# A change to a kernel

A Trainium2 kernel in Tile. Each change is traced through the code before it is run; then its result is given, and at the end why.

## The inputs

From the reference program:

~~~python
D_MODEL = 1024
BATCH = 1
SEQ = 256
DEPTH = 2
CHUNK = 64
Q_BLOCK = 128
D_MIX = D_MODEL
N_GROUPS = 4
GROUP_WIDTH = D_MIX // N_GROUPS
HEAD_DIM = 64
GROUP_HEADS = GROUP_WIDTH // HEAD_DIM
MLA_Q_LORA = D_MODEL // 4
MLA_KV_LORA = D_MODEL // 8
MLA_NOPE = HEAD_DIM
MLA_ROPE = HEAD_DIM // 2
MLA_V = HEAD_DIM
ROPE_BASE = 10000.0
DIFF_QK = HEAD_DIM // 2
IDX_HEADS = 8
IDX_DIM = 32
TOPK_MAX = 256
CONV_WIDTH = 3
NUM_BUCKETS = 32
MAX_DISTANCE = 128
N_BIAS_HEADS = 2 * GROUP_HEADS + GROUP_HEADS
NORM_EPS = 1e-6
NEG = -1e30
IN_COLS = sum(w for _, w in IN_SPLITS)
GRID_W = 64
CTX_LEN = 256
WIN_H = 8
WIN_W = 16
HD_A = 64
H_A = D_MODEL // 2 // HD_A
H_B = 4
DV_B = D_MODEL // 2 // H_B
DK_B = DV_B // 2
MLSTM_CHUNK = 64
HD_C = 128
H_C = D_MODEL // HD_C
KV_C = max(H_C // 4, 1)
ROPE_THETA = 10000.0
N_EXPERTS = 16
EXP_PER_GROUP = N_EXPERTS // N_GROUPS
TOP_K = 2
D_FF_EXPERT = D_MODEL // 2
N_EVEN = (DEPTH + 1) // 2
N_ODD = DEPTH // 2
D_MIX_2 = H_A * HD_A + H_B * DV_B
def setup_inputs(seed=0):
    out = dict(first_inputs(seed))
    for name, value in second_inputs(seed + 1).items():
        if name != "x":
            out[name + "_2"] = value
    return out
def setup_inputs(seed=0):
    import zlib
    import numpy as np
    out = dict(_drawn_inputs(seed))
    spreads = {}
    factors = {'mla_qa_g': 4.393,
     'mla_kva_g': 2.927,
     'na_q_norm_g_2': 4.927,
     'na_k_norm_g_2': 8.0,
     'na_rpb_2': 64.0,
     'gqa_q_norm_g_2': 8.0,
     'gqa_k_norm_g_2': 7.853}
    for name, (base, spread) in spreads.items():
        noise = np.random.default_rng([zlib.crc32(name.encode()), seed]).standard_normal(out[name].shape)
        drawn = base * np.exp(spread * noise) if base else spread * noise
        out[name] = __import__('jax').numpy.asarray(drawn.astype(out[name].dtype))
    for name, factor in factors.items():
        out[name] = (out[name] * factor).astype(out[name].dtype)
    return out
~~~

## The kernel

This version passes the check below. Parts that the changes do not touch are left out, as marked.

~~~python
import math
from contextlib import ExitStack
import numpy as np
import concourse.bass as bass
import concourse.tile as tile
from concourse import mybir
from concourse._compat import with_exitstack
F32 = mybir.dt.float32
F32R = mybir.dt.float32r
BF16 = mybir.dt.bfloat16
I32 = mybir.dt.int32
AF = mybir.ActivationFunctionType
ALU = mybir.AluOpType
AX = mybir.AxisListType
PSUM = bass.MemoryType.PSUM
DRAM = bass.MemoryType.DRAM
P = 128
D = 1024
S = 256
KD = D // P
EPS = 1e-6
BIG = 1e30
# ... lines 23 to 29 stand in the diff
ORDER0 = ("w", "wh", "wl")
RING = {"w": 3, "wh": 2, "wl": 2}
UW = 256
AHEAD = 1
POOLSPLIT = ()
INV_ROPE16 = np.float32(10000.0) ** (-np.arange(16, dtype=np.float32) / np.float32(16))
INV_ROPE32 = np.float32(10000.0) ** (-np.arange(32, dtype=np.float32) / np.float32(32))
def _bucket_line():
    rel = np.arange(-255, 256)
    n = np.abs(rel)
    nf = np.maximum(n, 8).astype(np.float32)
    large = 8 + (np.log(nf / np.float32(8)) / np.float32(math.log(16.0)) * np.float32(8)).astype(np.int32)
    large = np.minimum(large, 15)
    return np.where(rel > 0, 16, 0) + np.where(n < 8, n, large)
def _constants():
    p = np.arange(P)
    c = {}
    c["ident"] = np.eye(P, dtype=np.float32)
    ang = np.arange(S, dtype=np.float32)[:, None] * INV_ROPE16[None, :]
    cos, sin = np.cos(ang).T, np.sin(ang).T
    cc = np.concatenate([cos, cos], 0)
    ss = np.concatenate([-sin, sin], 0)
    sc = np.float32(-(96 ** -0.5))
    c["qtab"] = np.concatenate([np.ones((64, S)), cc, ss], 0) * sc
    c["ktab"] = np.concatenate([cc, ss, np.ones((64, S))], 0)
    m = np.arange(P)
    sa = np.zeros((P, P))
    for r in range(64):
        sa[r, 64 + r % 32] = 1
        sa[r, 96 + r % 32] = 1
    c["sel_rope"] = sa
    sb = np.zeros((P, P))
    for r in range(32):
        sb[64 + r, m % 32 == r] = 1
    c["sel_idx"] = sb
    oh = np.zeros((P, 512))
    oh[_bucket_line(), np.arange(511)] = -1
    c["flip"] = (p[:, None] + m[None] == 127).astype(np.float32)
    c["nflip64"] = -((p[:, None] // 64 == m[None] // 64) & (p[:, None] % 64 + m[None] % 64 == 63)).astype(np.float32)
    c["gm4"] = (p[:, None] // 32 == np.arange(4)[None]).astype(np.float32)
    c["gm2"] = (p[:, None] // 64 == np.arange(2)[None]).astype(np.float32)
    c["upper"] = (p[:, None] <= m[None]).astype(np.float32)
    c["lower"] = (p[:, None] >= m[None]).astype(np.float32)
    c["supper"] = (p[:, None] < m[None]).astype(np.float32)
    qc = p % 64
    kc = np.arange(64)
    st = np.clip(qc - 8, 0, 48)
    ok = (kc[None] >= st[:, None]) & (kc[None] < st[:, None] + 16)
    c["namask"] = np.where(ok, 0.0, BIG)
    c["rev4"] = np.tile(9.0 - np.arange(4), (P, 1))
    c["rank0"] = np.tile(3.0 - np.arange(16) % 4, (P, 1))
    c["pcol"] = p[:, None].astype(np.float32)
    c["t128"] = np.tile(128.0 * np.arange(4), (P, 1))
    c["iota128"] = np.tile(np.arange(128.0), (P, 1))
    c["iota16"] = np.tile(np.arange(16.0), (P, 1))
    first = ("flip", "qtab", "ktab", "sel_rope", "sel_idx")
    packs = []
    for names in (first, [n for n in c if n not in first]):
        off, o = {}, 0
        for n in names:
            off[n] = (o, c[n].shape[1])
            o += c[n].shape[1]
        packs.append((np.ascontiguousarray(np.concatenate([c[n] for n in names], 1), np.float32), off))
    t = np.arange(S)
    a = np.concatenate([(t // 64).astype(np.float32)[:, None] * INV_ROPE32,
                        (t % 64).astype(np.float32)[:, None] * INV_ROPE32], -1)
    co, si = np.cos(a), np.sin(a)
    rope2 = np.stack([np.concatenate([co, co], 1), np.concatenate([-si, si], 1)], 1)
    rope2 = rope2.reshape(2, P, 2, P).transpose(1, 0, 2, 3)
    return packs, np.ascontiguousarray(rope2, np.float32), np.ascontiguousarray(oh[:32], np.float32)
((FPACK, FOFF), (CPACK, COFF)), ROPE2, ONEHOT = _constants()
IN_SPLITS = (
    ("a_cq", 256), ("a_ckv", 128), ("a_krope", 32), ("a_gate", 256),
    ("b_q", 256), ("b_k", 256), ("b_v", 256), ("b_gate", 256),
    ("c_q", 256), ("c_k", 256), ("c_v", 256),
    ("c_qidx", 256), ("c_kidx", 32), ("c_widx", 8), ("c_gate", 256),
    ("d_b", 256), ("d_c", 256), ("d_h", 256), ("d_gate", 256),
)
_OFF = {}
_o = 0
# ... lines 110 to 155 left out
def _layout(i):
# ... lines 157 to 164 left out
    a["ctx"] = i["ctx_2"][0].reshape(2, P, D).transpose(1, 0, 2)
# ... lines 166 to 190 left out
class Emit:
    def __init__(self, ctx, tc, io, out, dbg):
        self.ctx, self.tc, self.nc, self.io, self.out, self.dbg = ctx, tc, tc.nc, io, out, dbg
# ... lines 194 to 196 left out
    def pool(self, name, bufs=1, space=None, ctx=None, **kw):
        if space is not None:
            kw["space"] = space
        if space is not DRAM:
            kw.setdefault("reuse_waits", "tile")
        return (ctx or self.ctx).enter_context(self.tc.tile_pool(name=name, bufs=bufs, **kw))
    def pools(self, ctx, groups):
        ps = {n: self.pool(n, ctx=ctx) for n in groups}
# ... lines 205 to 337 left out
        for tag, bufs in (("pj", 3), ("lg", 2), ("tp", 2), ("po", 1)):
# ... lines 339 to 373 left out
        buf = self.dram.tile([12, 512], F32, tag="line", name="linebuf")
# ... lines 375 to 408 left out
    def softmax_rows(self, nl, n, bias, pool, tag, bufs=3):
# ... lines 410 to 434 left out
    def first_layer(self, l, pool):
        nc, io, cst = self.nc, self.io, self.cst
        x = self.x
        T = lambda shape, tag, bufs=None, dt=F32: pool.tile(shape, dt, tag=tag, name=tag, **({} if bufs is None else {"bufs": bufs}))
        if l == 1:
            nc.gpsimd.dma_start(self.xc, io["ctx"])
# ... lines 441 to 732 left out
    def first_block(self):
        nc, io = self.nc, self.io
        with ExitStack() as c:
            ada = self.pool("ada", ctx=c)
# ... lines 737 to 815 left out
    def mod_bcast(self, l, which, vec, pool, tag, bufs=None):
        t = pool.tile([P, D], F32, tag=tag, name=tag, **({} if bufs is None else {"bufs": bufs}))
# ... lines 818 to 857 left out
    def even_mixer(self, l):
        nc, io, cst = self.nc, self.io, self.cst
        NT = 4
        with ExitStack() as ctx:
            pool = self.pools(ctx, {"evenA0": ("nqT", "nv"), "evenA": ("mq", "mk", "E0", "E1", "hn", "nv1", "G2"), "evenC": None,
                                    "evenB": ("hT", "hTl", "mv", "ne", "hsq", "hraw")})
            T = lambda shape, tag, bufs=None, dt=F32: pool.tile(shape, dt, tag=tag, name=tag, **({} if bufs is None else {"bufs": bufs}))
# ... lines 865 to 1083 left out
                        nc.scalar.activation(p, ps, AF.Exp, bias=mn, scale=-1.0, accum_out=sm)
                        r = self.sm.tile([P, 1], F32, tag="smr", name="smr", bufs=8)
                        nc.vector.reciprocal(r, sm)
                        nc.vector.tensor_scalar(p, p, r, None, op0=ALU.mult)
                        tp = self.psum("tp", name="ntp")
                        for kt in range(4):
                            self.tr(tp[:, kt * P:(kt + 1) * P], p[:, kt * P:(kt + 1) * P])
                        self.copy(PT[:, :, qt], tp.rearrange("p (a s) -> p a s", a=4))
                    for kt in range(4):
                        self.mm(po[64 * j:64 * j + 64, 256:512], nv[:, kt, (2 * hb + j) * 64:(2 * hb + j + 1) * 64],
                                PT[:, kt].rearrange("p a s -> p (a s)"), kt == 0, kt == 3)
                    PC = T([P, 2, 2, P], f"E{j}")
                    ps = self.psum("lg", name="lgC")
                    p = T([P, 512], "ne", 3)
                    for qt in range(2):
                        s_ = ps[:, qt * S:(qt + 1) * S]
                        self.mm(s_, nqT[:, hb, qt * P:(qt + 1) * P], nkT[:, hb, j, 0:256], True, True)
                        mn = self.sm.tile([P, 1], F32, tag="mn", name="mn", bufs=8)
                        nc.vector.tensor_reduce(mn, s_, axis=AX.X, op=ALU.min)
                        sm = self.sm.tile([P, 1], F32, tag="smx", name="smx", bufs=8)
                        nc.scalar.activation(p[:, qt * S:(qt + 1) * S], s_, AF.Exp, bias=mn, scale=-1.0, accum_out=sm)
                        r = self.sm.tile([P, 1], F32, tag="smr", name="smr", bufs=8)
                        nc.vector.reciprocal(r, sm)
                        nc.vector.tensor_scalar(p[:, qt * S:(qt + 1) * S], p[:, qt * S:(qt + 1) * S], r, None, op0=ALU.mult)
                    tp = self.psum("tp", name="ntp")
                    for kt in range(2):
                        for qt in range(2):
                            self.tr(tp[:, (2 * kt + qt) * P:(2 * kt + qt + 1) * P], p[:, qt * S + kt * P:qt * S + (kt + 1) * P])
                    self.copy(PC, tp.rearrange("p (a b s) -> p a b s", a=2, b=2))
                    for kt in range(2):
                        self.mm(po[64 * j:64 * j + 64, 0:256], nv[:, kt, (2 * hb + j) * 64:(2 * hb + j + 1) * 64],
                                PC[:, kt].rearrange("p a s -> p (a s)"), kt == 0, kt == 1)
                self.copy(yN[:, hp], po)
            na = na_qkv(("nqT", "nkT", "nv"))
            yN = T([P, 4, 512], "mv")
            for hp in range(2):
                na_pair(hp, *na)
            na = na_qkv(("mq", "mk", "nv1"))
            mo = out_gate()
            for hp in range(2, 4):
                na_pair(hp, *na)
            yT = (T([P, KD, 512], "hT", dt=F32R), T([P, KD, 512], "hTl", dt=F32R))
            for hp in range(4):
                self.split(yT[0][:, hp], yT[1][:, hp], yN[:, hp], "gv"[hp % 2])
            for t in range(NT):
                sq = T([P, 4, P], "hsq", 1)
                nc.scalar.activation(sq, hm[:, t], AF.Square, scale=1.0 / math.sqrt(128))
                ss = self.sm.tile([P, 4], F32, tag="mss", name="mss")
                nc.vector.tensor_reduce(ss, sq, axis=AX.X, op=ALU.add)
                r = self.rsqrt(ss, 4, "mn_")
                y = T([P, 4, P], "hraw", 1)
                nc.vector.scalar_tensor_tensor(y, mo[:, t].rearrange("p (h d) -> p h d", h=4), 1.0, hm[:, t],
                                               op0=ALU.add, op1=ALU.mult)
                nc.vector.scalar_tensor_tensor(y, y, 0.5, r.unsqueeze(2).to_broadcast([P, 4, P]), op0=ALU.mult, op1=ALU.mult)
                tp = self.psum("tp", name="ytp")
                for h in range(4):
                    self.tr(tp[:, h * P:(h + 1) * P], y[:, h])
                for h in range(4):
                    hi, lo = (q[:, 4 + h, t * P:(t + 1) * P] for q in yT)
                    self.affine(hi, tp[:, h * P:(h + 1) * P], self.vcol("mln", h), eng="s")
                    nc.vector.scalar_tensor_tensor(lo, tp[:, h * P:(h + 1) * P], self.vcol("mln", h), hi.bitcast(F32),
                                                   op0=ALU.mult, op1=ALU.subtract)
            g1, cg1 = (T([P, D], tag) for tag in ("nqT", "nv"))
            for w_, g in enumerate((g1, cg1)):
                nc.gpsimd.dma_start(g, self.mod[l][w_:w_ + 1, 2 * D:3 * D].to_broadcast([P, D]))
            rwA = self.router_prep(l, pool, "hraw")
            self.out_proj(yT, [(0, self.xc, cg1, 1), (2, self.x, g1, 0)], pool, rwA)
        self.dump("xe", self.x)
        self.dump("xce", self.xc)
    def odd_mixer(self, l):
        nc, io, cst = self.nc, self.io, self.cst
        with ExitStack() as ctx:
            pool = self.pools(ctx, {"oddA": None, "oddB": ("ne", "hsq", "g1", "gPT", "kT", "v", "qT", "rq", "nrq")})
            T = lambda shape, tag, bufs=None, dt=F32: pool.tile(shape, dt, tag=tag, name=tag, **({} if bufs is None else {"bufs": bufs}))
            self.units = self.stream([u for n in ("odd_w", "odd_out") for u in blocks(io[n])])
            def rope(o, n, tt, j=None):
                bc = lambda v, c: tt[:, :, v, None, c].to_broadcast([P, 2, 2, c.stop - c.start])
                nc.vector.tensor_tensor(o, n, bc(0, slice(0, P)), op=ALU.mult)
                s = T([P, 2, 2, P], "ropes", 2)
                for a in range(2):
# ... lines 1164 to 1169 stand in the diff
            G = [G[:, 0], G[:, 1]] + [T([P, D], tag) for tag in ("kT", "v")]
            for t in range(4):
                got = self.fetch(1, t, G[t])
            for t in range(4):
                w, x = t // 2, (self.x, self.xc)[t // 2][:, t % 2]
                g = G[t]
                self.combine(1, t, g, nc.vector)
                self.features1(x, self.rms_diag(x, g, T([P, P], "diag", 2)), hT, A[:, w], B[:, w], S - S * w + P * (t % 2), pool)
            self.dump("xm0", self.x)
            W = self.unit
            rt = T([P, 2, 2, P], "rope2")
            with self.tc.issue_after(got.ins):
                nc.gpsimd.dma_start(rt, io["rope2"])
            gg = T([P, 2, 2, P], "gg")
            with self.tc.issue_after(got.ins):
                nc.gpsimd.dma_start(gg, io["gqa_g"].rearrange("w (a d) -> (w a d)", a=2)[None].to_broadcast([P, 512])
                                    .rearrange("p (w a d) -> p w a d", w=2, a=2))
            tab = []
            for w_ in range(2):
                tt = T([P, 2, 2, P], f"tab{w_}")
                for t in range(2):
                    nc.gpsimd.tensor_tensor(out=tt[:, t], in0=rt[:, t], in1=gg[:, w_], op=ALU.mult)
                tab.append(tt)
            qT = T([P, 8, 256], "qT")
            rq = T([P, 2, 8], "rq")
            nrq = T([P, 2, 8], "nrq")
            for c in range(4):
                ps = self.proj_tok(W(), hT, 2).rearrange("p t (h d) -> p t h d", h=2)
                jk = T([P, 2, 2, P], "hsq")
                ss = self.sm.tile([P, 2, 2], F32, tag="qss", name="qss")
                for t in range(2):
                    for h in range(2):
                        nc.scalar.activation(jk[:, t, h], ps[:, t, h], AF.Square, scale=1.0 / math.sqrt(128),
                                             accum_out=ss[:, t, h:h + 1])
                r = self.rsqrt(ss.rearrange("p t h -> p (t h)"), 4, "qn").rearrange("p (t h) -> p t h", t=2)
                nc.gpsimd.tensor_copy(rq[:, :, 2 * c:2 * c + 2], r)
                nc.gpsimd.tensor_scalar(nrq[:, :, 2 * c:2 * c + 2], r, -1.0, None, op0=ALU.mult)
                q2 = T([P, 2, 2, P], "q2", 2)
                rope(q2, ps, tab[0])
                tp = self.psum("tp", name="qtp")
                for t in range(2):
                    for h in range(2):
                        self.tr(tp[:, (2 * h + t) * P:(2 * h + t + 1) * P], q2[:, t, h])
                nc.scalar.mul(qT[:, 2 * c:2 * c + 2], tp.rearrange("p (h s) -> p h s", h=2), -(128 ** -0.5))
            kT = T([P, 2, 512], "kT")
            v = T([P, 4, 2, P], "v")
            w = W()
            for t in range(0, 4, 2):
                kn = self.head_norm(self.proj_tok(w, hT, t).rearrange("p t c -> p (t c)"), 4, P, pool, "qn")
                kn = kn.rearrange("p (t h) d -> p t h d", t=2)
                k2 = T([P, 2, 2, P], "q2", 2)
                if t == 0:
                    nc.vector.tensor_tensor(k2.rearrange("p t h d -> p (t h) d"), kn.rearrange("p t h d -> p (t h) d"),
                                            gg[:, 1, 0, None].to_broadcast([P, 4, P]), op=ALU.mult)
                else:
                    rope(k2, kn, tab[1])
                tp = self.psum("tp", name="ktp")
                for j in range(2):
                    for h in range(2):
                        self.tr(tp[:, (2 * h + j) * P:(2 * h + j + 1) * P], k2[:, j, h])
                self.copy(kT[:, :, t * P:(t + 2) * P], tp.rearrange("p (h s) -> p h s", h=2))
            w = W()
            for t in range(0, 4, 2):
                self.copy(v[:, t:t + 2].rearrange("p t h d -> p t (h d)"), self.proj_tok(w, hT, t))
            yT = tuple(self.hold[j].tile([P, 8, 256], F32R, tag="wx", name="yT") for j in range(2))
            for h in range(8):
                kv = h // 4
                po = self.psum("po", name="poG")
                PT = T([P, 4, 2, P], "gPT", 2)
                for qt in range(2):
                    ps = self.psum("lg", name="lgG")
                    self.mm(ps, qT[:, h, qt * P:(qt + 1) * P], kT[:, kv], True, True)
                    mn = self.sm.tile([P, 1], F32, tag="mn", name="mn", bufs=8)
                    nc.vector.tensor_reduce(mn, ps, axis=AX.X, op=ALU.min)
                    nc.vector.tensor_mul(mn, mn, rq[:, qt, h:h + 1])
                    e = T([P, 512], "ne", 3)
                    sm = self.sm.tile([P, 1], F32, tag="smx", name="smx", bufs=8)
                    nc.scalar.activation(e, ps, AF.Exp, bias=mn, scale=nrq[:, qt, h:h + 1], accum_out=sm)
                    r = self.sm.tile([P, 1], F32, tag="smr", name="smr", bufs=8)
                    nc.vector.reciprocal(r, sm)
# ... lines 1250 to 1268 left out
    def route(self, l, NT, C, T, keep, table=True):
# ... lines 1270 to 1328 left out
        on = T([P, P], "onB", dt=BF16)
# ... lines 1330 to 1340 left out
        cnti = keep.tile([P, 1], I32, tag="cnti", name="cnti")
        nc.vector.tensor_copy(cnti, cnt)
        sidx = self.sm.tile([P, 2, NT], I32 if table else F32, tag=f"sidx{l}", name="sidx", bufs=1)
        wn = self.sm.tile([P, 2, NT], F32, tag=f"wn{l}", name="wn", bufs=1)
        comb = keep.tile([P, NT, NE], F32, tag="comb", name="comb")
# ... lines 1346 to 1353 left out
        if table:
# ... lines 1355 to 1359 left out
            ohr = T([P, 2 * NT, C], "r_ohr", dt=BF16)
            TT(ohr, cst["iota128"][:, None, :C].to_broadcast([P, 2 * NT, C]),
               rkc.rearrange("p c t -> p (c t)").unsqueeze(2).to_broadcast([P, 2 * NT, C]), ALU.is_equal)
            n = 0
            for j in range(2 * NT):
                for v in (vp, vt):
                    self.mm(pt[:C, :NE], ohr[:, j], v[:, j], n == 0, n == 4 * NT - 1)
                    n += 1
            tab = keep.tile([C, NE], I32, tag="tab", name="tab")
            nc.vector.tensor_copy(tab, pt[:C, :NE])
        pick(pos, cst["iota16"][:, None, None].to_broadcast([P, 2, NT, NE]), "r_t17")
        pick(wn, sc[:, None].to_broadcast([P, 2, NT, NE]), "r_t17")
        nc.vector.scalar_tensor_tensor(pos, pos, float(C), rkc, op0=ALU.mult, op1=ALU.add)
        ov = T([P, 2, NT], "r_ov")
        nc.vector.tensor_scalar(ov, rkc, float(C) - 0.5, 1e6, op0=ALU.is_gt, op1=ALU.mult)
        nc.vector.scalar_tensor_tensor(sidx, ov, float(4 * P if table else 0), pos, op0=ALU.add, op1=ALU.add)
        TT(ws, wn[:, 0], wn[:, 1], ALU.add)
        nc.vector.reciprocal(ws, ws)
        TT(wn, wn, ws[:, None].to_broadcast([P, 2, NT]), ALU.mult)
        for c in range(2):
            t18 = R("r_t19", NE)
            TT(t18, oh[c], wn[:, c].unsqueeze(2).to_broadcast([P, NT, NE]), ALU.mult)
            if c == 0:
                nc.vector.tensor_copy(comb, t18)
            else:
                TT(comb, comb, t18, ALU.add)
        return sidx, wn, comb, cnti, tab, rn
    def moe_dense(self, l, NT, h2, comb, pool, tags, sidx=None, wn=None, yacc=None):
        nc, io, tc = self.nc, self.io, self.tc
        T = lambda shape, tag, bufs=None, dt=F32: pool.tile(shape, dt, tag=tag, name=tag, **({} if bufs is None else {"bufs": bufs}))
        cb = self.dram.tile([4 * NE, P], F32, tag="cbuf", name="cbuf")
        for t in range(NT):
            nc.gpsimd.dma_start(cb[t * NE:(t + 1) * NE].rearrange("e p -> p e"), comb[:, t])
        for t in range(NT):
# ... lines 1394 to 1396 left out
            for kk in range(0, KD, 4):
                tp = self.psum("tp", name="dht")
                for k in range(4):
                    self.tr(tp[:, k * P:(k + 1) * P], h2[:, t, (kk + k) * P:(kk + k + 1) * P])
                nc.vector.tensor_copy(hT[:, kk:kk + 4], tp.rearrange("p (k c) -> p k c", k=4))
            with tc.For_i(0, NE, 1) as e:
                wc = T([P, 1], "dwc")
                nc.sync.dma_start(wc, cb[bass.ds(e + t * NE, 1)].rearrange("o p -> p o"))
                for q in range(4):
# ... lines 1406 to 1410 left out
                    w2 = T([P, D], tags[2], 1 if tags[2] == "dw2" else 2)
# ... lines 1412 to 1418 left out
                    nc.vector.scalar_tensor_tensor(th, th, 1.0, ps[:, :P], op0=ALU.add, op1=ALU.mult)
                    nc.vector.scalar_tensor_tensor(th, th, 0.5, ps[:, P:2 * P], op0=ALU.mult, op1=ALU.mult)
                    tp = self.psum("tp", name="dt")
                    self.tr(tp[:, :P], th)
                    gT = T([P, P], "lgT")
                    nc.vector.tensor_copy(gT, tp[:, :P])
                    for c in range(2):
                        py = self.psum("lg", name="dy")
                        self.mm(py, gT, w2[:, c * 512:(c + 1) * 512], True, True)
                        nc.vector.scalar_tensor_tensor(ya[:, c * 512:(c + 1) * 512], py, wc, ya[:, c * 512:(c + 1) * 512],
                                                       op0=ALU.mult, op1=ALU.add)
            if yacc is None:
                nc.sync.dma_start(self.ybuf[t * P:(t + 1) * P], ya)
        if yacc is not None:
            return
        for c in range(2):
            nc.gpsimd.iota(sidx[:, c], pattern=[[P, NT]], base=0, channel_multiplier=1)
            nc.vector.memset(wn[:, c], 1.0 - c)
    def rows(self, cols, tags):
        out = []
        for j in range(2):
            ps = self.psum(tags[j], name="rows")
            for k in range(4):
                self.mm(ps[:, k * P:(k + 1) * P], cols[:, 4 * j + k:4 * j + k + 1].to_broadcast([P, P]), self.cst["ident"], True, True)
            out.append(ps)
        return out
    def moe_input(self, NT, pool, hpool, rn):
        nc = self.nc
        h2 = hpool.tile([P, NT, D], F32, tag="h2", name="h2")
        for w in range(NT // 2):
            pb = self.rows(self.modc[:, w, 24:32], ("pj", "pj"))
            bt = pool.tile([P, D], F32, tag="modb", name="modb", bufs=2)
            for j in range(2):
                nc.scalar.copy(bt[:, j * 512:(j + 1) * 512], pb[j])
            pa = self.rows(self.ffnA[:, w], ("lg", "lg"))
            for t in range(2 * w, 2 * w + 2):
                x = (self.x, self.xc)[w]
                for j in range(2):
                    js = slice(j * 512, (j + 1) * 512)
                    nc.vector.scalar_tensor_tensor(h2[:, t, js], x[:, t % 2, js], rn[:, t:t + 1], pa[j], op0=ALU.mult, op1=ALU.mult)
                (nc.vector if t % 2 else nc.gpsimd).tensor_add(h2[:, t], h2[:, t], bt)
                yield t, h2
    def overflow(self, cnti, NT, C):
        full = self.nc.values_load(cnti[0:1, 0:1], min_val=0, max_val=2 * NT * P)
        return self.tc.If(full > (C if THRESHOLD is None else THRESHOLD))
    def moe_weights(self, l, rings):
        io = self.io
        slots = [r for r, n in rings for _ in range(n)]
        i = 0
        for e in range(NE):
            ws = []
            for j in range(6):
                pool, tag = slots[i % len(slots)]
                src, shape = (io["w13"][l, e, j], [P, 2, 2, FF]) if j < 4 else (io["w2"][l, e, :, 2 * j - 8:2 * j - 6], [P, 2, D])
                ws.append(self.wload(src, shape, pool, tag))
                i += 1
            w2 = [h[:, k] for h in ws[4:] for k in range(2)]
            yield ws[:4], w2
    def expert_gate(self, ph, n, g):
        nc = self.nc
        nc.scalar.activation(g, ph[0:n], AF.Tanh, scale=0.5)
        nc.vector.scalar_tensor_tensor(g, g, 1.0, ph[0:n], op0=ALU.add, op1=ALU.mult)
        nc.vector.scalar_tensor_tensor(g, g, 0.5, ph[n:2 * n], op0=ALU.mult, op1=ALU.mult)
        return g
    def expert_hidden(self, XT, s0, w13, T):
        ph = self.psum("pj", name="ph")
        for k in range(KD):
            for i in range(2):
                self.mm(ph[64 * i:64 * i + 64], XT[:, k, s0:s0 + 64], w13[k // 2][:, i, k % 2], k == 0, k == KD - 1)
        return self.expert_gate(ph, 64, T([64, 512], "ga", 2))
    def moe_gather(self, l, NT, C):
        nc, io, cst = self.nc, self.io, self.cst
        off = bass.IndirectOffsetOnAxis
        with ExitStack() as ctx:
            keep = self.pool("moek", ctx=ctx)
            rx = [self.pool(f"ringx{i}", ctx=ctx) for i in range(RINGX[0])]
            with ExitStack() as c2:
                pool = self.pool("moep", ctx=c2)
                TP = lambda shape, tag, bufs=None, dt=F32: pool.tile(shape, dt, tag=tag, name=tag, **({} if bufs is None else {"bufs": bufs}))
                sidx, wn, comb, cnti, tab, rn = self.route(l, NT, C, TP, keep)
# ... lines 1499 to 1504 stand in the diff
            wx = lambda ps: tuple(((p, "wx"), 1) for p in ps)
            ring = lambda *tags: tuple(((self.ring, tag), RING[tag]) for tag in tags)
            weights = self.moe_weights(l, wx(rx[:6]) + ring("w") + wx(self.hold) + ring("wh", "wl") + wx(rx[6:] + rz))
            self.sidx, self.wn = sidx, wn
            for e, (w13, w2) in enumerate(weights):
                X = T([C, D], "X", XBUFS)
                nc.gpsimd.indirect_dma_start(out=X[:], out_offset=None, in_=self.hbuf[:],
                                             in_offset=off(ap=tab[:, e:e + 1], axis=0),
                                             bounds_check=NT * P - 1, oob_is_err=False)
                XT = T([P, KD, C], "XT", 2)
                for kk in range(0, KD, 4):
                    tp = self.psum("tp", name="xtp")
                    for k in range(4):
                        self.tr(tp[:, k * C:(k + 1) * C], X[:, (kk + k) * P:(kk + k + 1) * P])
                    self.copy(XT[:, kk:kk + 4], tp[:, :4 * C].rearrange("p (k c) -> p k c", k=4))
                ph, pq = self.psum("pj", name="ph"), self.psum("pj", name="pq")
                for k0 in range(0, KD, KSTEP):
                    for n, c0, c1, out in ((2, 0, 64, ph), (4, 64, 96, pq)):
                        for k in range(k0, k0 + KSTEP):
                            w = w13[k // 2][:, :, k % 2]
                            for i in range(n):
                                m = c1 - c0
                                self.mm(out[m * i:m * i + m, :1024 // n], XT[:, k, c0:c1],
                                        w[:, 2 * i // n, (i % (n // 2)) * 1024 // n:(i % (n // 2) + 1) * 1024 // n], k == 0, k == KD - 1)
                g = self.expert_gate(ph, 64, T([64, 512], "ga", 2))
                gq = self.expert_gate(pq[:, :256], 64, T([64, 256], "gq", 2))
                tp = self.psum("po", name="gtp")
                for f in range(4):
                    self.tr(tp[:, f * 64:(f + 1) * 64], g[:, f * P:(f + 1) * P])
                gT = T([P, 4, C], "gT", 2)
                for f in range(2):
                    self.tr(tp[:, 256 + f * 64:256 + (f + 1) * 64], gq[:, f * P:(f + 1) * P])
                nc.scalar.copy(gT[:, :, 64:96].rearrange("p (a f) c -> p a f c", a=2),
                               tp[:, 256:384].rearrange("p (f a c) -> p a f c", f=2, a=2))
                last = nc.vector.tensor_copy(gT[:, :, 0:64], tp[:, :256].rearrange("p (f c) -> p f c", f=4))
                py = self.psum("lg", name="py")
                for f in range(4):
                    for j in range(2):
                        self.mm(py[64 * j:64 * j + 64], gT[:, f, 0:64], w2[f][:, j * 512:(j + 1) * 512], f == 0, f == 3)
                ysb = T([P, 512], "ysb", 2)
                self.copy(ysb, py, "s")
                r0 = 4 * P + e * C
                nc.scalar.dma_start(self.ybuf[r0:r0 + 64].rearrange("p (j f) -> j p f", j=2), ysb)
                py = self.psum("lg", name="pyq")
                for f in range(4):
                    for j in range(4):
                        self.mm(py[32 * j:32 * j + 32, :256], gT[:, f, 64:96], w2[f][:, j * 256:(j + 1) * 256], f == 0, f == 3)
                ysq = T([P, 256], "ysq", 2)
                self.copy(ysq, py[:, :256], "s")
                nc.scalar.dma_start(self.ybuf[r0 + 64:r0 + 96].rearrange("p (j f) -> j p f", j=4), ysq)
                if e == NE - 2:
                    self.combine_first(l)
            with self.tc.issue_after(last.ins):
                for t in range(NT):
                    self.combine(0, t, self.first[t // 2][:, t % 2], (nc.vector, nc.gpsimd)[t // 2])
    def fetch(self, c, t, G):
        n = 4 * P + (NE - 1 + c) * CAP
        return self.nc.gpsimd.indirect_dma_start(out=G, out_offset=None, in_=self.ybuf[:n],
                                          in_offset=bass.IndirectOffsetOnAxis(ap=self.sidx[:, c, t:t + 1], axis=0),
                                          bounds_check=n - 1, oob_is_err=False)
    def combine(self, c, t, G, eng):
        x = (self.x, self.xc)[t // 2][:, t % 2]
        self.nc.vector.scalar_tensor_tensor(G, G, self.wn[:, c, t:t + 1], self.g2[:, t // 2], op0=ALU.mult, op1=ALU.mult)
        eng.tensor_add(x, x, G)
    def combine_first(self, l):
        nc = self.nc
        self.g2 = self.hold[2].tile([P, 2, D], F32, tag="wx", name="g2")
        self.first = []
        for w in range(2):
            for j, ps in enumerate(self.rows(self.modc[:, w, 40:48], ("pj", "pj"))):
                nc.scalar.copy(self.g2[:, w, j * 512:(j + 1) * 512], ps)
        for w in range(2):
            G = self.hold[w].tile([P, 2, D], F32, tag="wx", name="G0")
            for j in range(2):
                self.fetch(0, 2 * w + j, G[:, j])
            self.first.append(G)
    def moe_onehot(self, l, NT):
        nc, io, cst = self.nc, self.io, self.cst
        C = 64
        with ExitStack() as ctx:
            keep = self.pool("moek", ctx=ctx)
            h2p = self.pool("moeh", ctx=ctx)
            rx = [self.pool(f"ringx{i}", ctx=ctx) for i in range(RINGX[1])]
            with ExitStack() as c2:
                pool = self.pool("moep", ctx=c2)
                TP = lambda shape, tag, bufs=None, dt=F32: pool.tile(shape, dt, tag=tag, name=tag, **({} if bufs is None else {"bufs": bufs}))
                sidx, wn, comb, cnti, _, rn = self.route(l, NT, C, TP, keep, table=False)
                for t, h2 in self.moe_input(NT, pool, h2p, rn):
                    pass
                self.dump(f"h{l}", h2)
            pool = self.pool("moe", ctx=ctx)
            T = lambda shape, tag, bufs=None, dt=F32: pool.tile(shape, dt, tag=tag, name=tag, **({} if bufs is None else {"bufs": bufs}))
            weights = self.moe_weights(l, tuple(((r, "wx"), 1) for r in rx) + tuple(((self.ring, tag), n) for tag, n in RING.items())
                                       + tuple(((r, "wx"), 1) for r in self.hold))
            yacc = T([P, NT, D], "yacc")
            for pr in range(NE // 2):
                oh, owT = T([P, NT, P], "oh", 2), T([P, NT, P], "owT", 2)
                tpw = self.psum("tp", name="owt")
                for t in range(NT):
                    sh = T([P, 2], "sh", 2)
                    nc.vector.tensor_scalar(sh, sidx[:, :, t], -float(P * pr), None, op0=ALU.add)
                    it = cst["iota128"]
                    o1 = T([P, P], "o1", 2)
                    nc.vector.tensor_scalar(o1, it, sh[:, 0:1], None, op0=ALU.is_equal)
                    nc.vector.scalar_tensor_tensor(oh[:, t], it, sh[:, 1:2], o1, op0=ALU.is_equal, op1=ALU.add)
                    o2 = T([P, P], "o2", 2)
                    nc.vector.tensor_scalar(o2, it, sh[:, 1:2], wn[:, 1, t:t + 1], op0=ALU.is_equal, op1=ALU.mult)
                    nc.vector.scalar_tensor_tensor(o2, o1, wn[:, 0, t:t + 1], o2, op0=ALU.mult, op1=ALU.add)
                    self.tr(tpw[:, t * P:(t + 1) * P], o2)
                self.copy(owT, tpw[:, :NT * P].rearrange("p (t s) -> p t s", t=NT), "s")
                XT = T([P, KD, P], "XT", 2)
                for kk in range(0, KD, 4):
                    px = self.psum("pj", name="px")
                    for k in range(4):
                        for t in range(NT):
                            self.mm(px[:, k * P:(k + 1) * P], h2[:, t, (kk + k) * P:(kk + k + 1) * P], oh[:, t], t == 0, t == NT - 1)
                    self.copy(XT[:, kk:kk + 4], px.rearrange("p (k c) -> p k c", k=4))
                Y = T([P, D], "Y", 2)
                for i in range(2):
                    w13, w2 = next(weights)
                    g = self.expert_hidden(XT, 64 * i, w13, T)
                    tp = self.psum("tp", name="gtp")
                    for f in range(4):
                        self.tr(tp[:, f * 64:(f + 1) * 64], g[:, f * P:(f + 1) * P])
                    gT = T([P, 4, C], "gT", 2)
                    self.copy(gT, tp[:, :256].rearrange("p (f c) -> p f c", f=4), "v")
                    py = self.psum("lg", name="py")
                    for f in range(4):
                        for j in range(2):
                            self.mm(py[64 * j:64 * j + 64], gT[:, f], w2[f][:, j * 512:(j + 1) * 512], f == 0, f == 3)
                    for j in range(2):
                        self.copy(Y[64 * i:64 * i + 64, j * 512:(j + 1) * 512], py[64 * j:64 * j + 64], "vs"[j])
                for t in range(NT):
                    for j in range(2):
                        po = self.psum("po" if j else "lg", name="yc")
                        self.mm(po, owT[:, t], Y[:, j * 512:(j + 1) * 512], True, True)
                        ya = yacc[:, t, j * 512:(j + 1) * 512]
                        js = slice(j * 512, (j + 1) * 512)
                        if pr == 0:
                            nc.vector.tensor_copy(ya, po)
                        elif pr < NE // 2 - 1:
                            nc.vector.tensor_add(ya, ya, po)
                        else:
                            tmp = T([P, 512], "ga", 2)
                            nc.vector.tensor_mul(tmp, po, g2[:, js])
                            nc.vector.tensor_add(res[:, t, js], res[:, t, js], tmp)
                            (nc.sync, nc.scalar)[j].dma_start(self.out[t * P:(t + 1) * P, js], res[:, t, js])
                if pr == NE // 2 - 2:
                    g2 = self.mod_bcast(l, 0, 5, rx[0], "wx")
                    res = rx[1].tile([P, NT, D], F32, tag="wx", name="res")
                    for t in range(NT):
                        nc.vector.tensor_mul(res[:, t], yacc[:, t], g2)
                        nc.gpsimd.tensor_add(res[:, t], res[:, t], self.x[:, t])
            with self.overflow(cnti, NT, C):
                self.moe_dense(l, NT, h2, comb, pool, ("Y", "Y", "XT"), yacc=yacc)
                for t in range(NT):
                    nc.vector.tensor_mul(yacc[:, t], yacc[:, t], g2)
                    nc.vector.tensor_add(res[:, t], self.x[:, t], yacc[:, t])
                    nc.sync.dma_start(self.out[t * P:(t + 1) * P], res[:, t])
    def second_block(self):
        nc, io = self.nc, self.io
        self.even_mixer(0)
        with ExitStack() as ctx:
            self.hold = [self.pool(f"hold{i}", ctx=ctx) for i in range(3)]
            self.moe_gather(0, 4, CAP)
            self.odd_mixer(1)
# ... lines 1671 to 1674 left out
def build(ctx, tc, io, out, dbg=None):
    e = Emit(ctx, tc, io, out, dbg)
# ... lines 1677 to 1683 left out
def tile_kernel(ctx: ExitStack, tc: tile.TileContext, io, out):
    build(ctx, tc, io, out)
# ... lines 1686 to 1700 left out
~~~

## The check

Each version is built for the chip and then run in the instruction-level simulator with its race detector on. The run must end, and the outputs must be finite and agree with the reference within bounds. A version can fail by a data race, a semaphore race, a deadlock, NaN or inf, wrong values, a read of memory that it has not written, or a refusal by the build. The simulator fills memory that was never written with NaN and refuses most reads of bytes that still belong to an earlier tile. Tile gives a tile its slot at its first write; tiles of one tag take their slots in the order in which the code first writes them, while other ready work may be reordered; a deadlock over slots is found when the kernel is built.

## Change 1, to the kernel above

~~~diff
--- before.py
+++ after.py
@@ -23,7 +23,7 @@
 NE = 16
 FF = 512
 CAP = 96
-RINGX = (7, 6)
+RINGX = (7, 5)
 RINGZ = 1
 XBUFS = 2
 KSTEP = 2
@@ -1164,6 +1164,8 @@
                     sa, sb = slice(64 * a, 64 * a + 64), slice(64 - 64 * a, 128 - 64 * a)
                     nc.vector.tensor_tensor(s[:, :, :, sa], n[:, :, :, sb], bc(1, sa), op=ALU.mult)
                 nc.vector.tensor_add(o, o, s)
+            pad = T([P, 3000], "pad")
+            nc.gpsimd.memset(pad, 0.0)
             hT = (T([P, KD, 512], "hT", dt=F32R), T([P, KD, 512], "hTl", dt=F32R))
             A, B = self.mod_cols(l)
             G = T([P, 2, D], "qT")
@@ -1499,6 +1501,8 @@
                 for t, h2 in self.moe_input(NT, pool, pool, rn):
                     nc.scalar.dma_start(self.hbuf[t * P:(t + 1) * P], h2[:, t])
                 self.dump(f"h{l}", h2)
+                with self.overflow(cnti, NT, C):
+                    self.moe_dense(l, NT, h2, comb, pool, ("modb", "modb", "dw2", "dya"), sidx=sidx, wn=wn)
             rz = [self.pool(f"ringz{i}", ctx=ctx) for i in range(RINGZ)]
             pool = self.pool("moe", ctx=ctx)
             T = lambda shape, tag, bufs=None, dt=F32: pool.tile(shape, dt, tag=tag, name=tag, **({} if bufs is None else {"bufs": bufs}))
~~~

### Trace

1. The hunks in order.
 - `RINGX = (7, 5)`: the second entry sets the number of `ringx{i}` pools in `moe_onehot`; tag "wx".
 - `odd_mixer`: new tile `pad`, [128, 3000] F32, tag "pad", one buffer in `pool`, filled by a gpsimd memset.
 - `moe_gather`: `with self.overflow(cnti, NT, C): self.moe_dense(..., ("modb", "modb", "dw2", "dya"), sidx=sidx, wn=wn)` inside the `c2` scope; touches `cbuf`, `ybuf`, `sidx`, `wn`, tags "dwc", "dw2", "lgT" and PSUM tags "tp", "lg".

2. RINGX. `moe_gather` uses `RINGX[0]` = 7 still, with `rx[:6]` and `rx[6:]`. `moe_onehot` builds five pools and uses `rx[0]`, `rx[1]`. Its slot list is 5 + 3 + 2 + 2 + 3 = 15 where it was 16. `moe_weights` takes `slots[i % len(slots)]` for 96 loads; each expert holds six. Load 15 now reuses slot 0, load 16 slot 1.

3. Can the shorter ring deadlock? In the pair loop, `next(weights)` emits six loads, then their matmuls. Expert 0 takes slots 0–5, expert 1 slots 6–11, expert 2 slots 12–14 and 0–2. By then expert 0's readers precede in code, so slots free. The `hold` pools' "wx" tiles carry `yT`, `G0` and `g2` of earlier code; `moe_onehot` reached them before as well.

4. At pair 6, `g2 = self.mod_bcast(l, 0, 5, rx[0], "wx")` and `res` take slots 0 and 1 of the ring. Which weight loads come after? Pair 6 ends at expert 13, 84 loads done; pair 7 issues loads 84–95. With 16 slots, 84 % 16 = 4, so indices 4–15: slots 0 and 1 are not used again. With 15 slots, 84 % 15 = 9: loads 84–89 take 9–14, loads 90–95 take 0–5. Load 90 uses `rx[0]` and load 91 uses `rx[1]`, both tag "wx" with one buffer.

5. Does that clash? `g2` is first written after pair 6, then read in pair 7's `nc.vector.tensor_mul(tmp, po, g2[:, js])`, which follows expert 15's matmuls. Load 90, expert 15's first weight, is written into the same one-slot pool after `g2`. The slot is released only when all `g2` readers finish; those include pair 7's final multiply, which needs `Y`, which needs expert 15's hidden product, which needs load 90. That is a cycle: load 90 waits for `g2`'s last reader, and the reader waits for load 90.

6. Could `pools` or `wload` avoid it? `wx` is given as `((r, "wx"), 1)`, so each pool is its own one-buffer slot: `self.pool(f"ringx{i}", ctx=ctx)` has `bufs=1`. `wload` is left out, but `moe_weights` passes `pool, tag` and no buffer count; `res = rx[1].tile(... tag="wx")` equally passes none. The body of `mod_bcast` allocates `pool.tile([P, D], F32, tag=tag, ...)` with the default too. A prefetch inside `wload` could not move load 90 ahead of `g2` either: `moe_weights` is a generator, and expert 15's loads are only made at pair 7's second `next(weights)`.

7. Could the order of first writes be different? Tiles of one tag are first written in code order: `g2` at pair 6's end, load 90 in pair 7. `res` repeats it with load 91: `res` is read by pair 7's `tensor_add` and by the out DMAs, and also inside the overflow block after the loop. So the cycle stands twice. Tile's release depends on all accessors, so no early release exists.

8. `pad`. 3000 × 4 = 12000 bytes per partition. Does it fit in about 208 KiB? The pool groups and the hold and ring sizes of that scope are partly left out, so the total cannot be formed. Memset on gpsimd into SBUF is legal, and nobody reads `pad`. Space remains an open but unsupported risk.

9. The overflow block. `cnti` is int32 written by `tensor_copy`, read by `values_load`. `comb`, `sidx`, `wn`, `h2` are written before. With `table=True`, `sidx` is I32, fitting the `iota`; NT = 4 and base 0 give row t·128 + p, within the 512 rows dense writes at `self.ybuf[t * P:(t + 1) * P]`. The dense tags fit the arguments: `tags[2] == "dw2"` selects one buffer, as the code's test expects. `route` gives experts offset `4 * P`, agreeing with those reserved rows. Later expert stores write from row 512 on, so they do not overlap. This hunk matches the code's own hooks and closes as consistent.

10. Ranking. The ring cycle is certain on every schedule: load 90 against `g2`, load 91 against `res`, in `moe_onehot`'s last pair. Slot deadlocks are found at build. The possible space refusal of `pad` cannot be shown from the printed lines and ranks below. The forecast is a deadlock over the "wx" slot of `ringx0`.

Verdict before the run: it deadlocks (chance of passing: 4 in 100).

### Result

The version deadlocked.

~~~text
DeadlockException: Deadlock detected!
Tile w_14248 (needed by I-14249, InstDMACopy from kernel.py::265) is waiting for a slot of tag 'wx' of pool 'ringx0' (bufs=1); all of that tag's slots are held by wx_14146.
Tile w_14250 (needed by I-14251, InstDMACopy from kernel.py::265) is waiting for a slot of tag 'wx' of pool 'ringx1' (bufs=1); all of that tag's slots are held by res_14148.
If the tiles on a line above must be live at the same time, raise bufs= for their tag or give some of them another tag.
  line 1701, in kernel: with _tile.TileContext(nc, schedule_with_timeline_sim=True) as tc:
~~~

## Trying a fix

Steps 4, 5 and 7 found it: `w_14248` is load 90, waiting in `ringx0` for `wx_14146`, the `g2` tile; `w_14250` is load 91, waiting in `ringx1` for `res_14148`. A repair must keep loads 84–95 off `rx[0]` and `rx[1]` with five pools.

~~~diff
--- before.py
+++ after.py
@@ -1599,5 +1599,5 @@
             pool = self.pool("moe", ctx=ctx)
             T = lambda shape, tag, bufs=None, dt=F32: pool.tile(shape, dt, tag=tag, name=tag, **({} if bufs is None else {"bufs": bufs}))
-            weights = self.moe_weights(l, tuple(((r, "wx"), 1) for r in rx) + tuple(((self.ring, tag), n) for tag, n in RING.items())
+            weights = self.moe_weights(l, tuple(((self.ring, tag), n) for tag, n in RING.items()) + tuple(((r, "wx"), 1) for r in rx)
                                        + tuple(((r, "wx"), 1) for r in self.hold))
             yacc = T([P, NT, D], "yacc")
~~~

With the seven `RING` slots first, `rx[0]` and `rx[1]` stand at indices 7 and 8 of 15. Loads 82 and 83 use them for expert 13; loads 84–95 take 9–14 and 0–5. So `g2` and `res` wait only for earlier readers and nothing later needs their slots. No space is added. The remaining risk is a fault in the dense block which the deadlock hid. Chance of passing: 79 in 100.

The patched version passed the check.

The pass confirms that the deadlock is gone with `RINGX = (7, 5)`, `pad` and the dense block kept; no run tested those hunks alone, and the patched version was not run on a chip. The patch cures the fault for the check. It gives up the old rotation: the first loads now take `self.ring` slots before `rx`. "A repair must keep loads 84–95 off" is too strong: moving `g2` and `res` to slots that loads 84–95 do not use would also remove the two waits, though no run tried it.

## Why change 1 failed

The deciding rule is stated with the check: a tile gets its slot at its first write, and tiles of one tag are first written in code order. With one buffer, a later tile therefore waits until every use of the earlier one is over, and no use may depend on the later tile. Before the change 16 slots protected these lines: 84 % 16 = 4, so the last 12 loads used indices 4 to 15.

On a chip. The build stops while the instructions are being ordered, so no program exists and nothing reaches a chip.

The trace in hindsight. Step 4 decided it with the slot indices, step 5 closed the cycle through `Y`, and step 7 added `res`.

Step 6 did not have `wload`'s body, but argued from the printed `moe_weights` and the one-buffer pools; the bufs=1 in the message confirms it.

The space doubt on `pad` in step 8 is settled for the patched version, which builds with all 3000 columns. The overflow block of step 9 is unaltered and the patched version passes with it; the result does not show whether its branch was taken.

To carry over. When the length of a rotating slot list changes and some of its one-buffer slots are taken over by other tiles near the end, recompute the index of every remaining load modulo the new length. Check that none lands on a slot whose new holder still has a use that depends on that load.
